# A change to a kernel

A Trainium2 kernel in raw Bass. Each change is traced through the code before it is run; then its result is given, and at the end why.

## The inputs

From the reference program:

~~~python
D_MODEL = 1024
BATCH = 1
SEQ = 512
DEPTH = 1
D_CONV = D_MODEL
CONV_K = 3
HEAD_DIM = 64
N_HEADS = D_MODEL // HEAD_DIM
N_KV_HEADS = 4
GROUP = N_HEADS // N_KV_HEADS
D_ATTN = N_HEADS * HEAD_DIM
D_KV = N_KV_HEADS * HEAD_DIM
WINDOW = 128
BLOCK = 128
ROPE_THETA = 10000.0
D_FF = 2816
N_MOD = 9
EPS = 1e-6
ADA_INIT = 0.5
NEG_INF = -1e30
IN_SPLITS = [D_CONV, D_CONV, D_CONV, D_ATTN, D_KV, D_KV, D_MODEL, D_MODEL]
IN_OFFSETS = [int(o) for o in np.cumsum(IN_SPLITS)[:-1]]
D_IN = int(sum(IN_SPLITS))
MEM_LEN = 256
MIX_WIDTH = D_MODEL
HGRN_WIDTH = MIX_WIDTH // 2
MLSTM_WIDTH = MIX_WIDTH - HGRN_WIDTH
HGRN_HEADS = 4
HGRN_HEAD_DIM = HGRN_WIDTH // HGRN_HEADS
MLSTM_HEADS = 4
MLSTM_HEAD_DIM = MLSTM_WIDTH // MLSTM_HEADS
CONV_WIDTH = 5
XATTN_HEADS = 4
XATTN_HEAD_DIM = D_MODEL // XATTN_HEADS
D_FF_2 = 4 * D_MODEL
CHUNK = 64
NORM_EPS = 1e-6
MLSTM_FGATE_BIAS = 3.0
D_IN_2 = 5 * HGRN_WIDTH + 4 * MLSTM_WIDTH + 4 * MLSTM_HEADS
_drawn_inputs = setup_inputs
def setup_inputs(seed=0):
    out = dict(first_inputs(seed))
    for name, value in second_inputs(seed + 1).items():
        if name != "x":
            out[name + "_2"] = value
    return out
def setup_inputs(seed=0):
    import zlib
    import numpy as np
    out = dict(_drawn_inputs(seed))
    spreads = {}
    factors = {'g_ffn1': 5.853,
     'sinks': 8.0,
     'g_ffn2': 6.203,
     'norm_xattn_2': 8.0,
     'norm_mem_2': 7.83,
     'hgrn_norm_2': 2.776,
     'mlstm_conv_b_2': 8.0,
     'mlstm_norm_2': 3.161,
     'norm_mlp_2': 6.451}
    for name, (base, spread) in spreads.items():
        noise = np.random.default_rng([zlib.crc32(name.encode()), seed]).standard_normal(out[name].shape)
        drawn = base * np.exp(spread * noise) if base else spread * noise
        out[name] = __import__('jax').numpy.asarray(drawn.astype(out[name].dtype))
    for name, factor in factors.items():
        out[name] = (out[name] * factor).astype(out[name].dtype)
    return out
~~~

## The kernel

This version passes the check below. Parts that the changes do not touch are left out, as marked.

~~~python
import math
from contextlib import ExitStack
import numpy as np
import concourse.bass as bass
from concourse import mybir
ALU = mybir.AluOpType
ACT = mybir.ActivationFunctionType
AX_X = mybir.AxisListType.X
F32 = mybir.dt.float32
F32R = mybir.dt.float32r
U8 = mybir.dt.uint8
P = 128
S = 512
D = 1024
DC = D // P
NB = S // P
# ... lines 17 to 30 left out
MLP_PARTS = 4
SCORE_SCALE = HD ** -0.5
XATTN_SCALE = (D // NH2) ** -0.5
# ... lines 34 to 45 left out
V_GATE = V_FFN[1] + V_FFN_LEN
# ... lines 47 to 51 left out
V_MLP = V_XO + DC
V_END = V_MLP + 2 * MLP_PARTS * DC
# ... lines 54 to 78 left out
N_MEM, N_FFN1, N_MIX, N_FFN2, N_FINAL, N_XATTN, N_MLP, N_OUT, N_MIX2 = range(9)
GAIN = {N_FFN1: 0, N_MIX: 1, N_FFN2: 2, N_FINAL: 3, N_MIX2: 4, N_MEM: 5, N_XATTN: 6, N_MLP: 7, N_OUT: 8}
# ... lines 81 to 89 left out
CON, N_CON = columns(("ident", P), ("ones", P), ("rot", P), ("tri", 2 * P), ("win", 2 * P), ("sel", 8 * P))
SUM, NEG_MAX, SINK, DEN, RDEN, ROW_MAX = range(6)
def build(nc, x_in, mem_in, vec_in, con_in, rope_in, mask_in, w8_in, w6_in, out):
    with ExitStack() as ctx:
        def sb(name, shape, dt=F32):
            return ctx.enter_context(nc.sbuf_tensor(name, shape, dt))
        def sem(name):
            return ctx.enter_context(nc.semaphore(name))
        bank = [ctx.enter_context(nc.psum_tensor(f"bank{i}", [P, S], F32)) for i in range(8)]
        raw = [sb(f"raw{i}", [P, DC * P]) for i in range(4)]
        whi = [sb(f"whi{i}", [P, DC * P], F32R) for i in range(2)]
        wlo = [sb(f"wlo{i}", [P, DC * P], F32R) for i in range(2)]
        xT = sb("xT", [P, DC, S])
        hhi = sb("hhi", [P, DC, S], F32R)
        hlo = sb("hlo", [P, DC, S], F32R)
        ghi = sb("ghi", [P, DC, S], F32R)
        glo = sb("glo", [P, DC, S], F32R)
        mem_hi = ghi[:, 0:4, :].rearrange("p c (a t) -> p (c a) t", t=MEM)
        mem_lo = glo[:, 0:4, :].rearrange("p c (a t) -> p (c a) t", t=MEM)
# ... lines 109 to 115 left out
        eps_col = sb("eps_col", [P, 1])
# ... lines 117 to 124 left out
        square = [sb(f"square{i}", [P, S]) for i in range(2)]
        square_sum = sb("square_sum", [P, S])
        rstd = sb("rstd", [P, S])
# ... lines 128 to 172 left out
        ml_h = (gate_in[1][:], square_sum[:])
# ... lines 174 to 181 left out
        xv = place(2, D)
# ... lines 183 to 190 left out
        ones = con[:, CON["ones"]:CON["ones"] + P]
# ... lines 192 to 201 left out
        small_in, con_landed, mask_landed = sem("small_in"), sem("con_landed"), sem("mask_landed")
        rope_in_s = sem("rope_landed")
        x_landed = sem("x_landed")
        mem_landed = sem("mem_landed")
        xvT_done, xv_done, kv_out, kv_in = sem("xvT_done"), sem("xv_done"), sem("kv_out"), sem("kv_in")
        landed = [sem(f"landed{i}") for i in range(4)]
        w_hi = sem("w_hi")
        w_split = sem("w_split")
        unit_done = sem("unit_done")
        evac = [sem(f"evac{i}") for i in range(2)]
        ada_step = sem("ada_step")
        ada_done = sem("ada_done")
        cact_ready = sem("cact_ready")
        setup_v = sem("setup_v")
        setup_a = sem("setup_a")
        mods_done = sem("mods_done")
        sq_done, sq_added, sum_done = sem("sq_done"), sem("sq_added"), sem("sum_done")
        rstd_ln, rstd_done = sem("rstd_ln"), sem("rstd_done")
        normed_done, h_hi, h_ready = sem("normed_done"), sem("h_hi"), sem("h_ready")
        op_src, op_hi, op_ready = sem("op_src"), sem("op_hi"), sem("op_ready")
        rot_done, rope_mul, rope_done = sem("rot_done"), sem("rope_mul"), sem("rope_done")
        vT_done, vtok_done = sem("vT_done"), sem("vtok_done")
        conv_step, pad_done = sem("conv_step"), sem("pad_done")
        score_done, masked, row_max, neg_max = sem("score_done"), sem("masked"), sem("row_max"), sem("neg_max")
        sink_sum, exp_done, den_done, rden_done = sem("sink_sum"), sem("exp_done"), sem("den_done"), sem("rden_done")
        prob_done, turned, turned_out = sem("prob_done"), sem("turned"), sem("turned_out")
        pv_done, pv_out, x_half = sem("pv_done"), sem("pv_out"), sem("x_half")
        gated = sem("gated")
        gate_chain, acol_done = sem("gate_chain"), sem("acol_done")
        sig_done, fk_done = sem("sig_done"), sem("fk_done")
        lev_done, lev_taken, decay, sc_taken = sem("lev_done"), sem("lev_taken"), sem("decay"), sem("sc_taken")
        o2_done, hsq_done, hsum_done, hln_done, hrs_done, hnorm_t = (
            sem("o2_done"), sem("hsq_done"), sem("hsum_done"), sem("hln_done"), sem("hrs_done"), sem("hnorm_t"))
        tap_done, qk_done = sem("tap_done"), sem("qk_done")
        rows_exp, rows_out, neg_m_in, em_in = sem("rows_exp"), sem("rows_out"), sem("neg_m_in"), sem("em_in")
        pair_done, dm_done, s_exp, s_done = sem("pair_done"), sem("dm_done"), sem("s_exp"), sem("s_done")
        nd_done, abs_done, ml_step = sem("nd_done"), sem("abs_done"), sem("ml_step")
# ... lines 239 to 245 stand in the diff
                return eng.wait_ge(x_landed, 16)
            if n == N_MEM:
                return eng.wait_ge(mem_landed, 16)
            v = {N_MIX: V_MIX - DC, N_FFN2: V_WO, N_FINAL: V_GATE - DC, N_XATTN: V_WO2, N_MLP: V_XO,
                 N_OUT: V_END - DC}[n] + c
            eng.wait_ge(evac[v % 2], v // 2 + 1)
        def norm_src(n, c):
            return memT[:, c, :] if n == N_MEM else xT[:, c, :]
        def width(n):
            return MEM if n == N_MEM else S
        NORMED_AT = {N_MEM: 0, N_FFN1: 0, N_MIX: 8, N_FFN2: 16, N_FINAL: 24, N_XATTN: 32, N_MLP: 32, N_OUT: 32}
        def gain_col(n, c):
            return gscale[:, GAIN[n] * DC + c:GAIN[n] * DC + c + 1]
        H_AT = {N_MEM: 0, N_FFN1: 8, N_MIX: 16, N_FFN2: 24, N_MIX2: 32, N_XATTN: 40, N_MLP: 48}
# ... lines 260 to 293 left out
        def _(sp):
# ... lines 295 to 298 left out
            user = {raw_of(v): (w_split, v + 1) for v in range(V_END)}
# ... lines 300 to 311 left out
            for part, kc in enumerate(FF_PARTS):
# ... lines 313 to 317 left out
                with sp.Fori(1, kc // 2) as i:
                    for k in range(4):
                        sp.wait_ge(w_split, v0 + k - 1 + 4 * i)
# ... lines 321 to 328 left out
            def run(v0, v1, w0, kc=DC):
                for k in range(4):
                    load_at(raw_of(v0 + k), w0 + k, kc)
                if v1 - v0 >= 8:
                    with sp.Fori(1, (v1 - v0) // 4) as i:
                        for k in range(4):
                            sp.wait_ge(w_split, v0 + k - 3 + 4 * i)
# ... lines 336 to 342 left out
            run(V_XQ, V_END, kv0 + 2 * DC)
            sp.wait_ge(stored, 16 * DC)
        @block.gpsimd
        def _(pool):
# ... lines 347 to 349 left out
            pool.dma_start(xT[:], x_in).then_inc(x_landed, 16)
# ... lines 351 to 371 left out
            for n in range(N_OUT + 1):
# ... lines 373 to 387 left out
                for c in range(1, DC - 1):
                    pool.wait_ge(sq_done, DC * n + c + 1)
                    if c > 1:
                        pool.wait_ge(sq_added, (DC - 2) * n + c - 1)
                    nc.gpsimd.tensor_tensor(square_sum[:, 0:w], square_sum[:, 0:w], square[c % 2][:, 0:w],
                                            ALU.add).then_inc(sq_added, 1)
                    if n == N_FINAL:
# ... lines 395 to 397 left out
                        nc.gpsimd.tensor_tensor(fsq_sum, fsq_sum, fsq[c % 2], ALU.add).then_inc(fsq_added, 1)
        @block.scalar
        def _(act):
            nxt = [0]
            def split(v, dv=0, u=None, du=0):
# ... lines 403 to 405 left out
                if v >= 2 or not isinstance(dv, int):
                    act.wait_ge(unit_done, v - 1 + 4 * dv)
                nc.scalar.activation(whi[v % 2][:, 0:kc * P], raw[u % 4][:, 0:kc * P], ACT.Copy).then_inc(w_hi, 1)
            def split_next(v):
                if nxt[0] <= v + 1 < V_END:
                    split(v + 1)
                    nxt[0] = v + 2
            def norm_square(n, c):
# ... lines 414 to 417 left out
                if c > 2:
                    act.wait_ge(sq_added, (DC - 2) * n + c - 2)
                dst = square_sum if c == 0 else square[c % 2]
                nc.scalar.activation(dst[:, 0:w], norm_src(n, c), ACT.Square).then_inc(sq_done, 1)
            def norm_stats(n, start=0, second=None):
                w = width(n)
                if second is not None:
                    split(second)
                    nxt[0] = second + 1
                for c in range(start, DC):
                    norm_square(n, c)
                stats(n)
            def stats(n):
                root, src = (mem_rstd, bank[4][:, 0:MEM]) if n == N_MEM else (rstd[:], bank[4][:])
                act.wait_ge(sum_done, n + 1)
                if NORMED_AT[n] > 0:
                    act.wait_ge(normed_done, NORMED_AT[n])
                nc.scalar.activation(root, src, ACT.Ln, bias=eps_col[:, 0:1], scale=1.0 / D).then_inc(rstd_ln, 1)
                act.wait_ge(rstd_ln, n + 1)
                nc.scalar.activation(root, root, ACT.Exp, scale=-0.5).then_inc(rstd_done, 1)
            def scaled_hi(n, c):
                x_ready(act, n, c)
                scale = fin_mix[:, 0, c:c + 1] if n == N_FINAL else gain_col(n, c)
                nc.scalar.activation(h_out(n, c)[0], norm_src(n, c), ACT.Identity, bias=zero_col[:, 0:1],
                                     scale=scale).then_inc(h_hi, 1)
            def shifted_hi(n, c):
                act.wait_ge(normed_done, NORMED_AT[n] + c + 1)
                nc.scalar.activation(hhi[:, c, :], normed[c % 2][:], ACT.Identity, bias=shift(n, c)).then_inc(h_hi, 1)
# ... lines 446 to 448 left out
            def operand_hi(j, c):
                nc.scalar.activation(ghi[:, c, :], opnd[j % 2][:], ACT.Copy).then_inc(op_hi, 1)
            def evacuate(v, out_ap, func, bias=None, scale=1.0, n=S):
                b = bank[v % 2][:, 0:n]
                if bias is None:
                    nc.scalar.activation(out_ap, b, func, scale=scale).then_inc(evac[v % 2], 1)
                else:
                    nc.scalar.activation(out_ap, b, func, bias=bias, scale=scale).then_inc(evac[v % 2], 1)
            def swiglu(f):
                base, j0 = V_FFN[f], J_FFN[f]
                for part, kc in enumerate(FF_PARTS):
                    v0, j1 = base + 24 * part, j0 + 8 * part
                    def body(i, last):
                        ru = 2 if f == 0 else 1
                        for k in range(2):
# ... lines 464 to 472 left out
                            elif not last:
# ... lines 474 to 477 left out
                            if isinstance(i, int):
                                g = slice(2 * i + k, 2 * i + k + 1)
# ... lines 480 to 482 left out
                            nc.scalar.activation(ghi[:, g, :], opnd[k][:].unsqueeze(1), ACT.Copy).then_inc(op_hi, 1)
                    body(0, False)
                    with act.Fori(1, kc // 2 - 1) as i:
# ... lines 486 to 497 left out
            nc.scalar.activation(lbt[:, 1, :], lbt[:, 0, :], ACT.Exp).then_inc(setup_a, 1)
# ... lines 499 to 540 left out
            def step_exp(i, S_, n_keys_lo, sink):
                act.wait_ge(neg_max, i + 1)
                for hh in range(4):
                    ins = nc.scalar.activation(S_[i % 2][:, hh, n_keys_lo:], S_[i % 2][:, hh, n_keys_lo:], ACT.Exp,
                                               bias=stat[:, i % 2, NEG_MAX, hh:hh + 1],
# ... lines 546 to 594 left out
            for c in range(DC):
# ... lines 596 to 598 left out
                nc.scalar.activation(ghi[:, c, :], qT[:, c, :], ACT.Copy).then_inc(op_hi, 1)
# ... lines 600 to 609 left out
            norm_stats(N_FFN2, DC - 1, V_FFN[1] + 1)
# ... lines 611 to 616 left out
            nc.scalar.activation(rstd[:], bank[4][:], ACT.Ln, bias=eps2_col[:, 0:1], scale=1.0 / D).then_inc(fr_ln, 1)
            act.wait_ge(sum_done, N_FINAL + 1)
            nc.scalar.activation(square_sum[:], bank[5][:], ACT.Ln, bias=eps_col[:, 0:1],
                                 scale=1.0 / D).then_inc(rstd_ln, 1)
            act.wait_ge(fr_ln, 1)
            nc.scalar.activation(rstd[:], rstd[:], ACT.Exp, scale=-0.5).then_inc(fr_done, 1)
            act.wait_ge(rstd_ln, N_FINAL + 1)
            nc.scalar.activation(square_sum[:], square_sum[:], ACT.Exp, scale=-0.5).then_inc(rstd_done, 1)
# ... lines 625 to 628 left out
            nc.scalar.activation(row["z"][0:8, :], row["z"][0:8, :], ACT.Identity,
                                 bias=vcol("b_gate", 1, 8)).then_inc(gate_chain, 1)
            nc.scalar.activation(row["ig"][0:8, :], row["ig"][0:8, :], ACT.Identity,
                                 bias=vcol("b_gate", 0, 8)).then_inc(gate_chain, 1)
# ... lines 633 to 635 left out
            nc.scalar.activation(row["t"][0:8, :], row["t"][0:8, :], ACT.Exp, scale=-1.0).then_inc(gate_chain, 1)
            act.wait_ge(gate_chain, 4)
            nc.scalar.activation(row["t"][0:8, :], row["t"][0:8, :], ACT.Ln, bias=1.0).then_inc(gate_chain, 1)
# ... lines 639 to 649 left out
            def group_unit(v):
                if v < V_ML:
# ... lines 652 to 655 left out
                    if k in (1, 2):
                        f, kk, bnd = s[f"f{k - 1}"], s[f"k{k - 1}"], 4 * (k - 1) + h
                        nc.scalar.activation(kk, f, ACT.Sigmoid, bias=neg_b_in[:, col:col + 1],
                                             scale=-1.0).then_inc(sig_done, 1)
                        nc.scalar.activation(f, f, ACT.Sigmoid, bias=b_in(col)).then_inc(sig_done, 1)
                        act.wait_ge(sig_done, 4 * h + 2 * k - 1)
                        nc.scalar.activation(kk, kk, ACT.Identity, bias=zero_col[:, 0:1],
                                             scale=lbs[:, 1, bnd:bnd + 1]).then_inc(fk_done, 1)
                        act.wait_ge(sig_done, 4 * h + 2 * k)
                        nc.scalar.activation(f, f, ACT.Identity, bias=lbs[:, 0, bnd:bnd + 1],
                                             scale=lbs[:, 1, bnd:bnd + 1]).then_inc(unit_in, 1)
                    else:
                        dst, func = unit_dst(v), ACT.Identity if k == 3 else ACT.Silu
                        nc.scalar.activation(dst, dst, func, bias=b_in(col)).then_inc(unit_in, 1)
                else:
# ... lines 671 to 674 left out
                    nc.scalar.activation(dst, dst, func, bias=b_in(col)).then_inc(unit_in, 1)
# ... lines 676 to 678 left out
            def silu_qk(h, k):
                act.wait_ge(tap_done, 10 * h + 5 * k + 5)
                nc.scalar.activation(ml_qk[h % 2][k], ml_qk[h % 2][k], ACT.Silu,
                                     bias=vcol("mconv_b", 4 * k + h)).then_inc(qk_done, 1)
# ... lines 683 to 688 left out
            def decays(h):
# ... lines 690 to 692 left out
                for b in range(NB):
                    for dr in range(2):
                        t0, t1, at_ = s_range(dr, b)
                        bias = acol[:, dr, b, 4 * dr + h:4 * dr + h + 1]
                        d = at_ + b * P - t0
                        ins = nc.scalar.activation(sT[h % 2][:, d:d + P], ml_dm[:, dr, b * P:(b + 1) * P], ACT.Exp, bias=bias)
                        lo, hi = ((b + 1) * P, S) if dr == 0 else (0, b * P)
                        if lo < hi:
                            ins = nc.scalar.activation(sT[h % 2][:, at_ + lo - t0:at_ + hi - t0], neg_m[:, dr, lo:hi], ACT.Exp,
                                                       bias=bias)
                    ins.then_inc(s_exp, 1)
            def head_square(src):
                nc.scalar.activation(square[0][:], src, ACT.Square).then_inc(hsq_done, 1)
            def head_rstd(h):
                act.wait_ge(hsum_done, h + 1)
                nc.scalar.activation(square[1][:], bank[4][:], ACT.Ln, bias=eps_col[:, 0:1],
                                     scale=1.0 / P).then_inc(hln_done, 1)
                act.wait_ge(hln_done, h + 1)
                nc.scalar.activation(square[1][:], square[1][:], ACT.Exp, scale=-0.5).then_inc(hrs_done, 1)
            def head_hi(h):
                act.wait_ge(op_src, h + 1)
                nc.scalar.activation(ghi[:, h, :], opnd[h % 2][:], ACT.Copy).then_inc(op_hi, 1)
# ... lines 715 to 724 left out
            for h, units in unit_groups():
                for sl, v in enumerate(units):
# ... lines 727 to 734 left out
                    if sl == 1 and h == 0:
                        act.wait_ge(gate_chain, 14)
                        for r0 in (64, 96):
                            nc.scalar.activation(gate_rows[r0:r0 + 8, :], gate_rows[r0:r0 + 8, :], ACT.Exp).then_inc(rows_exp, 1)
# ... lines 739 to 805 left out
            for c in range(DC + 4):
# ... lines 807 to 815 left out
                if c >= 5 and c % 2 == 1:
                    act.wait_ge(pv_out, 16 + (c - 5) // 2 + 1)
                    for e in range(2):
                        nc.scalar.activation(ghi[:, c - 5 + e, :], xq[:, c - 5 + e, :], ACT.Copy).then_inc(op_hi, 1)
# ... lines 820 to 826 left out
            def mlp(i, last):
                for c in range(DC):
                    v = V_MLP + c
                    split(v + 1, 4 * i, raw_of(v + 1), 4 * i)
                    if c == 0 and isinstance(i, int) and i == 0:
                        stats(N_MLP)
                    act.wait_ge(evac[v % 2], v // 2 + 1 + 8 * i)
                    act.wait_ge(op_ready, J_MLP + c - 1 + DC * i)
                    nc.scalar.activation(opnd[c % 2][:], gate_in[c % 2][:], ACT.Square).then_inc(op_src, 1)
                    act.wait_ge(op_src, 8 + c + 1 + DC * i)
                    nc.scalar.activation(ghi[:, c, :], opnd[c % 2][:], ACT.Copy).then_inc(op_hi, 1)
                for c in range(DC):
                    v = V_MLP + DC + c
                    if c < DC - 1 or not last:
                        split(v + 1, 4 * i, raw_of(v + 1), 4 * i)
                    if last and c > 0:
                        norm_square(N_OUT, c - 1)
            mlp(0, False)
# ... lines 845 to 854 stand in the diff
            def split(v, dv=0):
                kc = chunks_of(v)
                u = raw_of(v)
                dve.wait_ge(w_hi, v + 1 + 4 * dv)
                nc.vector.tensor_tensor(wlo[v % 2][:, 0:kc * P], raw[u % 4][:, 0:kc * P],
                                        whi[v % 2][:, 0:kc * P].bitcast(F32), ALU.subtract).then_inc(w_split, 1)
            def split_next(v):
                if nxt[0] <= v + 1 < V_END:
                    split(v + 1)
                    nxt[0] = v + 2
            def stt(out_ap, in0, scalar, in1, op0, op1):
                return nc.vector.scalar_tensor_tensor(out=out_ap, in0=in0, scalar=scalar, in1=in1, op0=op0, op1=op1)
            def norm(n):
                dve.wait_ge(rstd_done, n + 1)
                for c in range(DC):
                    if n in H_AT:
                        if c >= 2:
                            shifted_lo(n, c - 2)
                        norm_scale(n, c)
                    else:
                        stt(xT[:, c, :], xT[:, c, :], gain_col(n, c), rstd[:], ALU.mult, ALU.mult).then_inc(normed_done, 1)
                if n in H_AT:
                    shifted_lo(n, DC - 2)
                    shifted_lo(n, DC - 1)
            def norm_scale(n, c):
                dve.wait_ge(h_ready, H_AT[n] + max(c - 1, 0))
                stt(normed[c % 2][:], xT[:, c, :], gain_col(n, c), rstd[:], ALU.mult, ALU.mult).then_inc(normed_done, 1)
            def shifted_lo(n, c):
                dve.wait_ge(h_hi, H_AT[n] + c + 1)
                stt(hlo[:, c, :], normed[c % 2][:], shift(n, c), hhi[:, c, :].bitcast(F32), ALU.add,
                    ALU.subtract).then_inc(h_ready, 1)
            def scaled_lo(n, c):
                scale = fin_mix[:, 0, c:c + 1] if n == N_FINAL else gain_col(n, c)
                dve.wait_ge(h_hi, H_AT[N_MIX2 if n == N_FINAL else n] + c + 1)
                hi, lo = h_out(n, c)
                stt(lo, norm_src(n, c), scale, hi.bitcast(F32), ALU.mult, ALU.subtract).then_inc(h_ready, 1)
            def operand_lo(j, c, src=None, bufs=None):
                hi, lo = bufs or (ghi, glo)
# ... lines 893 to 895 left out
            def residual(v, c, scale=None, dv=0):
                dve.wait_ge(unit_done, v + 1 + 4 * dv)
                if scale is None:
                    ins = nc.vector.tensor_tensor(xT[:, c, :], bank[v % 2][:], xT[:, c, :], ALU.add)
                else:
                    ins = stt(xT[:, c, :], bank[v % 2][:], scale, xT[:, c, :], ALU.mult, ALU.add)
                ins.then_inc(evac[v % 2], 1)
            def ada(a, da=0):
# ... lines 904 to 908 left out
                for c in range(DC):
# ... lines 910 to 912 left out
                    else:
                        dve.wait_ge(ada_step, DC * (a - ADA_HEAD_N) + c + DC * da)
                        ins = stt(acc, w, cact[:, c:c + 1], acc, ALU.mult, ALU.add)
                    ins.then_inc(ada_step, 1)
            def take_mods(a0, a1, upto=None):
                dve.wait_ge(ada_done, upto or a1)
                nc.vector.tensor_tensor(mods[:, a0:a1], bank[7][:, a0:a1], vec[:, VEC["b_ada"] + a0:VEC["b_ada"] + a1],
                                        ALU.add).then_inc(mods_done, 1)
            def swiglu(f):
                base, j0 = V_FFN[f], J_FFN[f]
                for part, kc in enumerate(FF_PARTS):
                    v0, j1 = base + 24 * part, j0 + 8 * part
                    def body(i, last):
                        for k in range(2):
# ... lines 927 to 933 left out
                            elif not last:
# ... lines 935 to 945 left out
                            if isinstance(i, int):
                                g = slice(2 * i + k, 2 * i + k + 1)
                            else:
                                g = bass.ds(2 * i + k, 1)
                            nc.vector.tensor_tensor(glo[:, g, :], opnd[k][:].unsqueeze(1), ghi[:, g, :].bitcast(F32),
                                                    ALU.subtract).then_inc(op_ready, 1)
                    body(0, False)
                    with dve.Fori(1, kc // 2 - 1) as i:
# ... lines 954 to 962 left out
                    for c in range(DC):
# ... lines 964 to 966 left out
                        residual(v + c, c, mod(2 if f == 0 else 8, c))
                        if f == 1 and part == 2:
# ... lines 969 to 971 left out
                            stt(fsq_sum if c == 0 else fsq[c % 2], xT[:, c, :], fin_mix[:, 1, c:c + 1], xT[:, c, :],
# ... lines 973 to 978 left out
            for t, val in ((zero_col, 0.0), (eps_col, EPS), (eps2_col, EPS * EPS)):
# ... lines 980 to 993 left out
            nc.vector.tensor_scalar(lbs[:, 1, :], lbs[:, 0, :], -1.0, 1.0, ALU.mult, ALU.add).then_inc(setup_v, 1)
# ... lines 995 to 1000 left out
            nc.vector.tensor_scalar(fin_mix[:, 1, :], fin_mix[:, 1, :], EPS, None, ALU.add).then_inc(setup_v, 1)
# ... lines 1002 to 1015 left out
            stt(gscale[:, 0:DC], mods[:, DC:2 * DC], 1.0, gain[:, 0:DC], ALU.add, ALU.mult).then_inc(mods_done, 1)
# ... lines 1017 to 1030 left out
            for n in (N_MIX, N_FFN2):
                k = SH[n] + 1
                g = slice(GAIN[n] * DC, (GAIN[n] + 1) * DC)
                stt(gscale[:, g], mods[:, k * DC:(k + 1) * DC], 1.0, gain[:, g], ALU.add, ALU.mult).then_inc(mods_done, 1)
# ... lines 1035 to 1038 left out
            nc.vector.tensor_tensor(level_mask[:], mask_f32[:, 0::2, :], mask_f32[:, 1::2, :], ALU.add).then_inc(pad_done, 1)
            nc.vector.tensor_scalar(tri, tri, BIG, -BIG, ALU.mult, ALU.add)
            split_next(V_MIX)
            norm(N_MIX)
# ... lines 1043 to 1046 left out
            for j in range(10):
# ... lines 1048 to 1059 left out
                nc.vector.tensor_tensor(dst, ra, rb, ALU.add).then_inc(rope_done, 1)
# ... lines 1061 to 1065 left out
            def softmax_first(i, S_, lo, sink, scale):
# ... lines 1067 to 1072 left out
                for a in range(2):
                    src = bank[2 + a][:].rearrange("p (h k) -> p h k", k=2 * P)[:, :, lo:]
                    dst = S_[p][:, 2 * a:2 * a + 2, lo:]
                    if sink:
                        mask = win[:, lo:].unsqueeze(1).to_broadcast([P, 2, 2 * P - lo])
                        stt(dst, src, scale, mask, ALU.mult, ALU.add).then_inc(masked, 1)
                    else:
                        nc.vector.tensor_scalar(dst, src, scale, None, ALU.mult).then_inc(masked, 1)
# ... lines 1081 to 1083 left out
                if sink:
                    g = i // 4
                    stt(stat[:, p, NEG_MAX, :], stat[:, p, ROW_MAX, :], -1.0, neg_sink[:, 4 * g:4 * g + 4], ALU.mult,
                        ALU.min).then_inc(neg_max, 1)
                    dve.wait_ge(neg_max, i + 1)
                    nc.vector.tensor_tensor(stat[:, p, SINK, :], stat[:, p, NEG_MAX, :],
                                            vec[:, VEC["sinks"] + 4 * g:VEC["sinks"] + 4 * g + 4],
                                            ALU.add).then_inc(sink_sum, 1)
# ... lines 1092 to 1094 left out
            def softmax_last(i, S_, lo, sink):
# ... lines 1096 to 1098 left out
                if sink:
                    nc.vector.tensor_tensor(stat[:, p, DEN, :], den, stat[:, p, SINK, :], ALU.add).then_inc(den_done, 1)
# ... lines 1101 to 1138 left out
            def gate_unit(v, base):
                c, k = divmod(v - base, 2)
                split_next(v)
                if k == 1:
# ... lines 1143 to 1147 left out
                    else:
# ... lines 1149 to 1151 left out
                        nc.vector.tensor_tensor(merged[:, c, :], merged[:, c, :], conv_out, ALU.add).then_inc(gated, 1)
# ... lines 1153 to 1180 left out
            def unit_evac(v):
# ... lines 1182 to 1186 left out
                nc.vector.tensor_tensor(unit_dst(v), bank[v % 2][:], rstd[:], ALU.mult).then_inc(evac[v % 2], 1)
            def x_final(c):
                dve.wait_ge(rstd_done, N_FINAL + 1)
                stt(xT[:, c, :], xT[:, c, :], gain_col(N_FINAL, c), square_sum[:], ALU.mult,
                    ALU.mult).then_inc(normed_done, 1)
            scaled_lo(N_FINAL, DC - 1)
            split_next(V_GATE)
            for dr in range(2):
                for t in "qk":
                    for cols in (slice(0, 2), slice(S + 2, S + 4)):
                        ins = nc.vector.memset(ml[dr][t][:, cols], 0.0)
# ... lines 1198 to 1201 left out
            nc.vector.tensor_tensor(R["z"], bank[2][0:8, :], rstd[0:8, :], ALU.mult)
            nc.vector.tensor_tensor(R["ig"], bank[V_GATE % 2][0:8, :], rstd[0:8, :], ALU.mult).then_inc(evac[V_GATE % 2], 1)
# ... lines 1204 to 1212 left out
            link(stt(R["lf"], R["z"], 0.0, R["t"], ALU.min, ALU.subtract))
            for dr in range(2):
# ... lines 1215 to 1219 left out
                link(nc.vector.tensor_tensor_scan(rev(R[f"cum{dr}"]), rev(R["lf"]), rev(R["lf"]), 0.0, ALU.add, ALU.bypass))
# ... lines 1221 to 1223 left out
                link(stt(gate_rows[64 + 32 * dr:72 + 32 * dr, :], R["t"], -1.0, R[f"cum{dr}"], ALU.mult, ALU.subtract))
            def head_out(h, src, gname, gate):
                dve.wait_ge(hrs_done, h + 1)
                stt(normed[0][:], src, vcol(gname, h % NH2), square[1][:], ALU.mult, ALU.mult).then_inc(hnorm_t, 1)
# ... lines 1228 to 1236 left out
            def update(s, m):
                f0, f1 = fsrc(s, 0, m), fsrc(s, 1, m)
                n, blk = S >> (m + 1), 1 << m
                if m < LEVELS:
                    for dr, f in enumerate((f0, f1)):
# ... lines 1242 to 1272 left out
            nc.vector.tensor_scalar(acol[:].rearrange("p a b c -> p (a b c)"), bank[3][:, 0:64], MLSTM_LOG_SCALE, None,
                                    ALU.add).then_inc(acol_done, 1)
            def tap(h, k, j):
# ... lines 1276 to 1282 left out
                else:
                    dve.wait_ge(tap_done, 10 * h + 5 * k + j)
                    ins = stt(dst, src, w, dst, ALU.mult, ALU.add)
                ins.then_inc(tap_done, 1)
            def taps(h, first, last):
                for i in range(first, last):
                    tap(h, *divmod(i, 5))
            def masked_rows(h):
# ... lines 1291 to 1293 left out
                for dr in range(2):
                    nc.vector.tensor_tensor(ml_dm[:, dr, :].rearrange("p (b t) -> p b t", t=P),
                                            neg_m[:, dr, :].rearrange("p (b t) -> p b t", t=P),
                                            tri[:, dr, :].unsqueeze(1).to_broadcast([P, NB, P]), ALU.add).then_inc(dm_done, 1)
# ... lines 1298 to 1305 left out
            def steps(h):
# ... lines 1307 to 1316 left out
                nc.vector.tensor_tensor(ml_h[0], ml_h[0], ml_h[1], ALU.add).then_inc(ml_step, 1)
# ... lines 1318 to 1320 left out
            for h, units in unit_groups():
                s = hg[h % 2]
                for sl, v in enumerate(units):
                    if sl == 0:
                        dve.wait_ge(fk_done, 2 * h + 2)
                        dve.wait_ge(unit_in, 5 * h + 3)
                        nc.vector.tensor_tensor(normed[1][:], s["k0"], s["k1"], ALU.add).then_inc(decay, 1)
# ... lines 1328 to 1400 left out
            for c in range(DC):
# ... lines 1402 to 1404 left out
                residual(V_WO2 + c, c)
# ... lines 1406 to 1410 left out
            for c in range(DC + 4):
                if c < DC:
# ... lines 1413 to 1416 left out
                    nc.vector.tensor_tensor(xq[:, c, :], bank[v % 2][:], rstd[:], ALU.mult).then_inc(evac[v % 2], 1)
# ... lines 1418 to 1426 left out
            for c in range(DC):
# ... lines 1428 to 1430 left out
                residual(V_XO + c, c)
            scaled_lo(N_MLP, DC - 1)
            def mlp(i, last):
                for c in range(DC):
                    v = V_MLP + c
                    split(v + 1, 4 * i)
                    dve.wait_ge(unit_done, v + 1 + 16 * i)
                    dve.wait_ge(op_src, 8 + c - 1 + DC * i)
                    if c == 0 and isinstance(i, int) and i == 0:
                        dve.wait_ge(rstd_done, N_MLP + 1)
                    stt(gate_in[c % 2][:], bank[v % 2][:], 0.0, rstd[:], ALU.max, ALU.mult).then_inc(evac[v % 2], 1)
                    dve.wait_ge(op_hi, J_MLP + c + 1 + DC * i)
                    nc.vector.tensor_tensor(glo[:, c, :], opnd[c % 2][:], ghi[:, c, :].bitcast(F32),
                                            ALU.subtract).then_inc(op_ready, 1)
                for c in range(DC):
# ... lines 1446 to 1457 stand in the diff
                kc = chunks_of(v)
                hi, lo = src
                pe.wait_ge(w_split, v + 1 + 4 * dv)
                if v >= 2 or not isinstance(dv, int):
                    pe.wait_ge(evac[v % 2], v // 2 + 2 * dv)
                wh, wl = whi[v % 2], wlo[v % 2]
                dst = bank[v % 2][:, 0:n]
                for c in range(kc):
                    if first is not None:
                        pe.wait_ge(first[0], first[1] + c + 1)
                    ws = slice(c * P, (c + 1) * P)
                    nc.tensor.matmul(dst, wh[:, ws], hi[:, c, :], start=c == 0, stop=False)
                    nc.tensor.matmul(dst, wh[:, ws], lo[:, c, :], start=False, stop=False)
                    ins = nc.tensor.matmul(dst, wl[:, ws], hi[:, c, :], start=False, stop=c == kc - 1)
                ins.then_inc(unit_done, 1)
            def unit_pair(v, src, first):
                hi, lo = src
                pe.wait_ge(w_split, v + 2)
# ... lines 1476 to 1478 left out
                for k in range(DC + 2):
                    for u, c in ((v, k), (v + 1, k - 2)):
# ... lines 1481 to 1484 left out
                        ws = slice(c * P, (c + 1) * P)
                        wh, wl, dst = whi[u % 2], wlo[u % 2], bank[u % 2]
                        nc.tensor.matmul(dst[:], wh[:, ws], hi[:, c, :], start=c == 0, stop=False)
                        nc.tensor.matmul(dst[:], wh[:, ws], lo[:, c, :], start=False, stop=False)
                        ins = nc.tensor.matmul(dst[:], wl[:, ws], hi[:, c, :], start=False, stop=c == DC - 1)
                        if c == DC - 1:
                            ins.then_inc(unit_done, 1)
            def unit_part(v, src, c0, c1, first=None):
                hi, lo = src
                if c0 == 0:
                    pe.wait_ge(w_split, v + 1)
                    pe.wait_ge(evac[v % 2], v // 2)
                wh, wl, dst = whi[v % 2], wlo[v % 2], bank[v % 2]
                for c in range(c0, c1):
                    if first is not None:
                        pe.wait_ge(first[0], first[1] + c + 1)
                    ws = slice(c * P, (c + 1) * P)
                    nc.tensor.matmul(dst[:], wh[:, ws], hi[:, c, :], start=c == 0, stop=False)
                    nc.tensor.matmul(dst[:], wh[:, ws], lo[:, c, :], start=False, stop=False)
                    ins = nc.tensor.matmul(dst[:], wl[:, ws], hi[:, c, :], start=False, stop=c == DC - 1)
                if c1 == DC:
                    ins.then_inc(unit_done, 1)
            def running(n):
                for _ in range(n):
                    nc.tensor.matmul(bank[5][:, 0:P], ones, rot, start=True, stop=True)
            H, G, M = (hhi, hlo), (ghi, glo), (mem_hi, mem_lo)
            def ada(a, da=0):
                pe.wait_ge(ada_step, DC * (a - ADA_HEAD_N + 1) + DC * da)
                col = slice(a + da, a + da + 1) if isinstance(da, int) else bass.ds(a + da, 1)
                nc.tensor.matmul(bank[7][:, col], ada_acc[a % 4], ones[:, 0:1], start=True,
                                 stop=True).then_inc(ada_done, 1)
            def norm_sum(n):
                b = bank[5 if n == N_FINAL else 4][:, 0:width(n)]
                pe.wait_ge(sq_added, (DC - 2) * (n + 1))
                nc.tensor.matmul(b, ones, square_sum[:, 0:width(n)], start=True, stop=False)
                pe.wait_ge(sq_done, DC * (n + 1))
                nc.tensor.matmul(b, ones, square[1][:, 0:width(n)], start=False, stop=True).then_inc(sum_done, 1)
            def swiglu(f):
                base, j0 = V_FFN[f], J_FFN[f]
                n = (N_FFN1, N_FFN2)[f]
                for part, kc in enumerate(FF_PARTS):
# ... lines 1526 to 1539 left out
                    with pe.Fori(1, kc // 2) as i:
# ... lines 1541 to 1564 left out
            for c in range(DC):
                ada_head(2 * c)
                ada_head(2 * c + 1)
                if c == 1:
                    pe.wait_ge(con_landed, 16)
                    norm_sum(N_MEM)
                if c == 6:
                    norm_sum(N_FFN1)
# ... lines 1573 to 1578 left out
            norm_sum(N_MIX)
# ... lines 1580 to 1637 left out
            for i in range(16):
                scores(i)
                for a, v in enumerate(slot_units(i)):
# ... lines 1641 to 1654 left out
            norm_sum(N_FFN2)
            running(20)
            swiglu(1)
            def gate_rows_of(dst, off):
                wh, wl = whi[V_GATE % 2], wlo[V_GATE % 2]
                for c in range(DC):
                    pe.wait_ge(h_ready, H_AT[N_MIX2] + c + 1)
                    ws = slice(c * P + off, c * P + off + 8)
                    nc.tensor.matmul(dst[0:8, :], wh[:, ws], hhi[:, c, :], start=c == 0, stop=False)
                    nc.tensor.matmul(dst[0:8, :], wh[:, ws], hlo[:, c, :], start=False, stop=False)
                    ins = nc.tensor.matmul(dst[0:8, :], wl[:, ws], hhi[:, c, :], start=False, stop=c == DC - 1)
                return ins
            pe.wait_ge(w_split, V_GATE + 1)
# ... lines 1668 to 1670 left out
            nc.tensor.matmul(bank[4][:], ones, fsq_sum, start=True, stop=False)
            pe.wait_ge(fsq_done, DC)
            nc.tensor.matmul(bank[4][:], ones, fsq[1], start=False, stop=True).then_inc(fsum_done, 1)
            norm_sum(N_FINAL)
# ... lines 1675 to 1696 left out
            def hg_item(h, z):
# ... lines 1698 to 1733 left out
                for k, (lhs, rhs) in enumerate(todo):
# ... lines 1735 to 1747 left out
            def head_sum(h):
# ... lines 1749 to 1751 left out
                nc.tensor.matmul(bank[4][:], ones, square[0][:], start=True, stop=True).then_inc(hsum_done, 1)
            for h, units in unit_groups():
                for sl, v in enumerate(units):
# ... lines 1755 to 1772 left out
            def num_den(h, b):
# ... lines 1774 to 1781 left out
                last = b == NB - 1
                for dr in range(2):
                    t0, t1, at_ = s_range(dr, b)
                    for lhs, dst in ((v, bank[6 + dr]), (ones, bank[(5, 3)[dr]])):
# ... lines 1786 to 1788 left out
                        ins = nc.tensor.matmul(dst[:, t0 + own:t1], lhs, sT[h % 2][:, at_ + own:at_ + t1 - t0], start=b == 0,
                                               stop=last)
                    if last:
# ... lines 1792 to 1861 left out
            norm_sum(N_XATTN)
            unit_part(V_XQ, H, 5, DC, first=(h_ready, H_AT[N_XATTN]))
            for c in range(DC + 4):
# ... lines 1865 to 1876 left out
                            ins = nc.tensor.matmul(bank[2 + n // 2][:, (n % 2) * 2 * P:(n % 2 + 1) * 2 * P],
                                                   xq[:, 2 * hh + e, n * P:(n + 1) * P], xk[:, 2 * hh + e, :],
                                                   start=e == 0, stop=e == 1)
                    ins.then_inc(score_done, 1)
                if c >= 3 and c % 2 == 1 and c < DC + 3:
                    turn_probs(16 + (c - 3) // 2, x_prob, range(2))
                if c >= 4 and c % 2 == 0:
                    hh = c // 2 - 2
                    pe.wait_ge(turned_out, 16 + hh + 1)
                    pe.wait_ge(pv_out, 16 + hh)
                    for e in range(2):
                        for kb in range(2):
                            ins = nc.tensor.matmul(bank[6 + e][:], xv[:, kb, (2 * hh + e) * P:(2 * hh + e + 1) * P],
                                                   x_probT[:, kb, :], start=kb == 0, stop=kb == 1)
# ... lines 1891 to 1900 stand in the diff
            unit_part(V_MLP, H, 5, DC, first=(h_ready, H_AT[N_MLP]))
            for c in range(1, DC):
# ... lines 1903 to 1911 stand in the diff
    con[i, CON["ident"] + i] = 1
    con[:, CON["ones"]:CON["ones"] + P] = 1
    for half in (0, HD):
        k = half + np.arange(HD // 2)
        con[k + HD // 2, CON["rot"] + k] = -1
        con[k, CON["rot"] + k + HD // 2] = 1
    con[:, CON["tri"]:CON["tri"] + P] = i[:, None] <= i[None, :]
    con[:, CON["tri"] + P:CON["tri"] + 2 * P] = i[:, None] >= i[None, :]
    diff = P + i[:, None] - np.arange(2 * P)[None, :]
    con[:, CON["win"]:CON["win"] + 2 * P] = np.where((diff >= 0) & (diff < P), 0, -1e30)
    for base in (0, 32, 64, 96):
        for r in range(8):
            con[base + r, CON["sel"] + r * P:CON["sel"] + (r + 1) * P] = 1
    mask = np.zeros((P, 2 * LEVELS, P), np.float32)
# ... lines 1926 to 1942 left out
def pack(a):
# ... lines 1944 to 1954 left out
    for part, (gu, down) in enumerate(swiglu(a["w1_gu"][0], a["w1_down"][0])):
# ... lines 1956 to 1964 left out
    b, c, u, q, k, v, zc, za = np.split(w_in, np.cumsum([D, D, D, D, 256, 256, D]), axis=1)
# ... lines 1966 to 1968 left out
    for gu, down in swiglu(a["w2_gu"][0], a["w2_down"][0]):
        w8.append(gu)
        (w8 if down.shape[2] == D else w6).append(down)
    w_in = a["w_in_2"][0]
    gates = np.zeros((D, P), np.float32)
    gates[:, :16] = w_in[:, 36 * P:]
    t = tiles(w_in[:, :36 * P]).reshape(9, 4, P, D)
    w8 += [tiles(gates), t[:5].transpose(1, 0, 2, 3).reshape(-1, P, D), t[5:].transpose(1, 0, 2, 3).reshape(-1, P, D),
           tiles(a["w_out_2"][0]), tiles(a["w_xkv_2"][0]), tiles(a["w_xq_2"][0]), tiles(a["w_xo_2"][0])]
    up = tiles(a["w_up_2"][0])
    for part in range(MLP_PARTS):
        w8 += [up[part * DC:(part + 1) * DC], tiles(a["w_down_2"][0][part * D:(part + 1) * D])]
    return np.concatenate(w8), np.concatenate(w6)
def pack_vectors(a):
    def cols(x):
# ... lines 1984 to 1988 left out
    for name, x in (("c", cols(a["c"])), ("b_ada", cols(a["b_ada"])), ("gain", cols(np.concatenate(gains))),
                    ("conv_w", cols(a["conv_w"])), ("b_in", cols(b_in[:36 * P])),
                    ("b_gate", b_in[36 * P:].reshape(2, 8).T), ("lb", cols(a["hgrn_lb_logits_2"])),
                    ("hgrn_g", cols(a["hgrn_norm_2"])), ("mconv_w", cols(a["mlstm_conv_w_2"])),
                    ("mconv_b", cols(a["mlstm_conv_b_2"])), ("mlstm_g", cols(a["mlstm_norm_2"])),
# ... lines 1994 to 1996 left out
def kernel(**inputs):
# ... lines 1998 to 2009 left out
    return np.ascontiguousarray(y.transpose(2, 1, 0)).reshape(1, S, D)
~~~

## The check

Each version is built for the chip and then run in the instruction-level simulator with its race detector on. The run must end, and the outputs must be finite and agree with the reference within bounds. A version can fail by a data race, a semaphore race, a deadlock, NaN or inf, wrong values, a read of memory that it has not written, or a refusal by the build. The simulator fills memory that was never written with NaN and refuses most reads of bytes that still belong to an earlier tile. The race detector takes semaphore waits and drains, with what follows from them, as order. Queue order serves between TensorE's matmuls and transposes, except in the row-tile case below; on another engine it does not order a compute instruction's write after an earlier compute instruction's read, whatever the distance. It also counts as data races, when nothing orders them, two engines on one PSUM bank and 32-partition quadrant, reads included; two matmuls from different row tiles of one tiling mode into one bank and quadrant; and two Pool instructions in which different Q7 cores both read or both write the same 16 partitions, the cores being counted from each operand's start partition. A wait on an engine's compute instruction covers its earlier compute instructions. Most reads of SBUF or PSUM bytes last written under another tensor's name are refused, padding included.

## Change 1, to the kernel above

~~~diff
--- before.py
+++ after.py
@@ -239,7 +239,11 @@
         fsq_done, fsq_added, fsum_done, fr_ln, fr_done = (
             sem("fsq_done"), sem("fsq_added"), sem("fsum_done"), sem("fr_ln"), sem("fr_done"))
         unit_in = sem("unit_in")
+        half_done, half_in, half_sq, half_sum, half_ln, half_root = (
+            sem("half_done"), sem("half_in"), sem("half_sq"), sem("half_sum"), sem("half_ln"), sem("half_root"))
         out_v, stored = sem("out_v"), sem("stored")
+        HALF = (slice(0, S // 2), slice(S // 2, S))
+        half_bank = (bank[(V_END - 1) % 2], bank[V_END % 2])
         block = ctx.enter_context(nc.Block())
         def x_ready(eng, n, c):
             if n == N_FFN1:
@@ -845,10 +849,19 @@
             with act.Fori(1, MLP_PARTS - 1) as i:
                 mlp(i, False)
             mlp(MLP_PARTS - 1, True)
-            norm_stats(N_OUT, DC - 1)
-            for c in range(DC):
-                act.wait_ge(normed_done, NORMED_AT[N_OUT] + c + 1)
-                act.dma_start(out[:, c, :], xT[:, c, :]).then_inc(stored, 16)
+            act.wait_ge(sq_added, (DC - 2) * N_OUT + DC - 3)
+            for hf, cols in enumerate(HALF):
+                act.wait_ge(half_in, hf + 1)
+                nc.scalar.activation(square[1][:, cols], xT[:, DC - 1, cols], ACT.Square).then_inc(half_sq, 1)
+                act.wait_ge(half_sum, hf + 1)
+                nc.scalar.activation(rstd[:, cols], bank[4 + hf][:, cols], ACT.Ln, bias=eps_col[:, 0:1],
+                                     scale=1.0 / D).then_inc(half_ln, 1)
+                act.wait_ge(half_ln, hf + 1)
+                nc.scalar.activation(rstd[:, cols], rstd[:, cols], ACT.Exp, scale=-0.5).then_inc(half_root, 1)
+            for hf, cols in enumerate(HALF):
+                for c in range(0, DC, 2):
+                    act.wait_ge(normed_done, NORMED_AT[N_OUT] + DC * hf + c + 2)
+                    act.dma_start(out[:, c:c + 2, cols], xT[:, c:c + 2, cols]).then_inc(stored, 16)
         @block.vector
         def _(dve):
             nxt = [0]
@@ -1446,12 +1459,22 @@
                     v = V_MLP + DC + c
                     if c < DC - 1 or not last:
                         split(v + 1, 4 * i)
-                    residual(v, c, dv=4 * i)
+                        residual(v, c, dv=4 * i)
             mlp(0, False)
             with dve.Fori(1, MLP_PARTS - 1) as i:
                 mlp(i, False)
             mlp(MLP_PARTS - 1, True)
-            norm(N_OUT)
+            for hf, cols in enumerate(HALF):
+                x = xT[:, DC - 1, cols]
+                dve.wait_ge(half_done, hf + 1)
+                nc.vector.tensor_tensor(x, half_bank[hf][:, cols], x, ALU.add).then_inc(half_in, 1)
+            for hf, cols in enumerate(HALF):
+                dve.wait_ge(half_root, hf + 1)
+                if hf == 0:
+                    dve.wait_ge(half_in, 2)
+                for c in range(DC):
+                    stt(xT[:, c, cols], xT[:, c, cols], gain_col(N_OUT, c), rstd[:, cols], ALU.mult,
+                        ALU.mult).then_inc(normed_done, 1)
         @block.tensor
         def _(pe):
             def unit(v, src, dv=0, n=S, first=None):
@@ -1891,10 +1914,10 @@
                     ins.then_inc(pv_done, 1)
             for c in range(DC):
                 unit(V_XO + c, G, first=(op_ready, J_XO) if c == 0 else None)
-            def mlp(i):
+            def mlp(i, last=False):
                 for c in range(DC):
                     unit(V_MLP + c, H, 4 * i)
-                for c in range(DC):
+                for c in range(DC - 1 if last else DC):
                     unit(V_MLP + DC + c, G, 4 * i, first=(op_ready, J_MLP + DC * i) if c == 0 else None)
             unit_part(V_MLP, H, 0, 5, first=(h_ready, H_AT[N_MLP]))
             norm_sum(N_MLP)
@@ -1903,9 +1926,34 @@
                 unit(V_MLP + c, H)
             for c in range(DC):
                 unit(V_MLP + DC + c, G, first=(op_ready, J_MLP) if c == 0 else None)
-            with pe.Fori(1, MLP_PARTS) as i:
+            with pe.Fori(1, MLP_PARTS - 1) as i:
                 mlp(i)
-            norm_sum(N_OUT)
+            mlp(MLP_PARTS - 1, True)
+            def half_part(hf, c0, c1):
+                v = V_END - 1
+                wh, wl, dst = whi[v % 2], wlo[v % 2], half_bank[hf][:, HALF[hf]]
+                for c in range(c0, c1):
+                    ws = slice(c * P, (c + 1) * P)
+                    nc.tensor.matmul(dst, wh[:, ws], ghi[:, c, HALF[hf]], start=c == 0, stop=False)
+                    nc.tensor.matmul(dst, wh[:, ws], glo[:, c, HALF[hf]], start=False, stop=False)
+                    ins = nc.tensor.matmul(dst, wl[:, ws], ghi[:, c, HALF[hf]], start=False, stop=c == DC - 1)
+                if c1 == DC:
+                    ins.then_inc(half_done, 1)
+            def half_sums(hf):
+                dst = bank[4 + hf][:, HALF[hf]]
+                pe.wait_ge(sq_added, (DC - 2) * (N_OUT + 1))
+                nc.tensor.matmul(dst, ones, square_sum[:, HALF[hf]], start=True, stop=False)
+                pe.wait_ge(half_sq, hf + 1)
+                nc.tensor.matmul(dst, ones, square[1][:, HALF[hf]], start=False, stop=True).then_inc(half_sum, 1)
+            pe.wait_ge(w_split, V_END)
+            v = V_END - 1
+            pe.wait_ge(evac[v % 2], v // 2)
+            half_part(0, 0, DC)
+            pe.wait_ge(evac[(v - 1) % 2], (v - 1) // 2 + 1)
+            half_part(1, 0, DC // 2)
+            half_sums(0)
+            half_part(1, DC // 2, DC)
+            half_sums(1)
 def constants():
     con = np.zeros((P, N_CON), np.float32)
     i = np.arange(P)
~~~

### Trace

1. The hunks in the diff's order.
 - Declarations: six semaphores `half_*`, `HALF` = columns 0:256 and 256:512, and `half_bank` = (`bank[(V_END-1)%2]`, `bank[V_END%2]`).
 - Scalar tail: `norm_stats(N_OUT, DC-1)` becomes half-width Square, Ln and Exp on `square[1]`, `rstd`, `bank[4]` and `bank[5]`. Stores become 8 DMAs of two chunks by 256 columns.
 - Vector `mlp`: `residual` moves under `if c < DC - 1 or not last`. The tail becomes two half residuals, then 16 half scalings of `xT`.
 - Tensor `mlp(i, last)`: drops the final unit when last. The Fori shrinks to i = 1, 2, and i = 3 is unrolled.
 - Tensor tail: `half_part` and `half_sums` replace the last unit and `norm_sum(N_OUT)`.

2. Unit numbering. `V_END = V_MLP + 64`, so V_END and V_MLP share parity. With L = V_END-1, `half_bank[0]` is `bank[L%2]` and `half_bank[1]` is the bank of L-1, for either parity. Weights sit in `whi[L%2]` and `wlo[L%2]`, which `half_part` takes.

3. Unrolled part i = 3 on TensorE: dv = 12 gives `w_split >= v+1+48` and `evac >= v//2+24`. For v = V_MLP+DC+6 the real unit is V_MLP+62 = L-1, so units run through L-1 and `unit_done` ends at V_END-1. The Fori covers parts 1 and 2 and part 0 is explicit, so four parts are covered.

4. Vector in the last part. For c = 0..6 it splits v+1 and then does the residual. At c = 6 it splits L, which brings `w_split` to V_END, the value in `pe.wait_ge(w_split, V_END)`. At c = 7 nothing runs when last. In earlier parts the `if` is true at c = 7, so the split and the residual both remain. No residual is lost except the one the halves replace.

5. Does anyone still wait for the dropped increments? The last `evac` was waited for by `x_ready(N_OUT, 7)`, which is gone. `sq_done` now ends at 8*7+7 = 63, and Pool at n = 7, c = 6 waits for 56+6+1 = 63. Pool's `sq_added` then ends at 48, the value in `half_sums`, (DC-2)*(7+1) = 48. The final `unit_done`, `rstd_done`, `rstd_ln` and `sum_done` for N_OUT have no remaining printed waiter. Printed SP loads use `w_split`, which still reaches V_END.

6. Stores: 2*4*16 = 128 = `16 * DC`, the final SP wait. `normed_done` stands at 32 before the tail, since `x_final` adds 8 onto 24 and the scaled norms add none. Scalar waits for 32+8*hf+c+2: 34, 36, 38, 40, then 42 to 48. The 16 stt instructions raise it to 48, and each DMA waits for both of its chunks. Half 1 writes columns 256:512 while the half 0 DMAs read 0:256, so no bytes are shared.

7. Bank reuse before the last unit. `evac[L%2] >= L//2`: unit L-2 of that parity leaves (L-2)//2+1 = L//2, so its reader has finished. For `half_bank[1]`, `evac[(L-1)%2] >= (L-1)//2+1` is exactly the residual of unit L-1. TensorE therefore cannot overwrite or collide with that DVE read. Operands: the first down unit waited for `op_ready` per c over all eight chunks, which covers `ghi` and `glo`.

8. Accumulation flags. `half_part(0)` starts at c = 0 and stops at c = 7 in its own bank. `half_part(1, 0, 4)` leaves a group open in `half_bank[1]` while `half_sums(0)` starts one in bank 4. PSUM's `first_mm`, as the Trainium skill has it, clears only the bank written, so the open group survives. c = 4..7 then continue with start False. The 256-column outputs fit one bank.

9. Banks 4 and 5: are older readers finished? `half_sums` waits for `sq_added >= 48`, which follows Scalar's square 6. That is after every earlier Scalar read, including `stats(N_MLP)` on bank 4 and the N_FINAL Ln on bank 5. Earlier Vector readers of these banks precede the residual awaited through `evac`. During Ln of half 0 on bank 4, TensorE writes only `half_bank[1]` and bank 5, and DVE reads only `half_bank[1]`, after its wait for `half_done` 2. No second engine is on bank 4, and `half_done` 2 orders the two on `half_bank[1]`.

10. Could the interleaving deadlock?
 - TensorE finishes `half_part(0)` (`half_done` 1), does c = 0..3 of half 1, and then blocks on `half_sq` 1.
 - Vector adds half 0 (`half_in` 1) and waits for `half_done` 2.
 - Scalar squares half 0 and waits for `half_sum` 1. TensorE gives it, then finishes half 1 (`half_done` 2) and waits for `half_sq` 2.
 - Scalar does Ln and Exp (`half_root` 1). Vector gives `half_in` 2, Scalar squares half 1, TensorE gives `half_sum` 2, and `half_root` 2 follows.
 The wait on `evac` of L-1 also closes: that residual needs the split of L, which needs `unit_done` V_END-2 from unit L-2, already issued.

11. `square[1]`: square 5 used it, and Pool's add for c = 5 is the fifth of n = 7, giving 42+5 = 47. Scalar waits for (DC-2)*7+8-3 = 47. Square of half 1 writes columns 256:512, and TensorE has read 0:256 by the `half_sum` 1 that Scalar waited for. These are disjoint.

12. `rstd`: the old wait on `normed_done` 32 is gone. Its last readers are the Vector stt instructions in `mlp`, which precede the half residual, and Scalar waits for `half_in` 1 before its Ln. Exp waits for `half_ln`. Vector reads each half after its `half_root`. Ln of half 1 beside the Vector read of half 0 touches other columns.

13. `xT` chunk 7: the half residual reads what part 2's residual wrote on the same engine. Queue order would not suffice, but `half_done` follows TensorE's wait on an `evac` from a later Vector instruction, so the order stands. The scaling of chunk 7 waits for `half_in` 2 plus `half_root`. That covers Vector's own writes and Scalar's square read. Chunks 0..6 were read by squares before `half_root` 1, and their residuals precede `half_in`.

14. Legality. The half residual has one PSUM input and one SBUF input, both at partition 0. Square, Ln and Exp are already used here. The DMA partition dimension stays first at 128, with 256 contiguous elements. Each new semaphore has one incrementing engine.

15. Same arithmetic: the same products in the same k order per column, and `gain_col(N_OUT)`, `eps_col` and scale 1/D are unchanged.

16. Weighing. No fault was found. The riskiest access is TensorE's write of half 1 into the bank of unit L-1, and `pe.wait_ge(evac[(v - 1) % 2], (v - 1) // 2 + 1)` closes it. Leftover doubt lies in unprinted lines and in how finely column-disjoint accesses to `xT`, `rstd` and `square[1]` are told apart. The forecast is a pass.

Verdict before the run: it passes the check (chance of passing: 88 in 100).

### Result

The version passed the check. It also gave the right result on a Trainium2 chip.

## Why change 1 passed

A near version failed with a data race:

~~~text
PsumBankConflict: PSUM bank conflict (core 0): PE WRITE(bank1) and the earlier DVE READ(bank1) both use PSUM bank 1, partitions 0-31, and nothing orders them: the earlier instruction is DVE instruction #1922 and engine PE is only synchronized with DVE instructions through #1921.
Prior Instruction I-7679 : DVE TensorTensor wait:S[unit_done]>=352 out=[dt.float32@xT_set+3072:[[4096, 128], [1, 512]]] in=[dt.float32@bank1_set:[[512, 128], [1, 512]], dt.float32@xT_set+3072:[[4096, 128], [1, 512]]] op=AluOpType.add  update:S[evac1]++1
[cut]
~~~

From that version to this one:

~~~diff
--- before.py
+++ after.py
@@ -1947,7 +1947,8 @@
                 nc.tensor.matmul(dst, ones, square[1][:, HALF[hf]], start=False, stop=True).then_inc(half_sum, 1)
             pe.wait_ge(w_split, V_END)
-            for b in range(2):
-                pe.wait_ge(evac[b], (V_END - 1 - b) // 2)
+            v = V_END - 1
+            pe.wait_ge(evac[v % 2], v // 2)
             half_part(0, 0, DC)
+            pe.wait_ge(evac[(v - 1) % 2], (v - 1) // 2 + 1)
             half_part(1, 0, DC // 2)
             half_sums(0)
~~~

The place most easily broken is `half_bank[1]`, `bank[V_END % 2]`. It is the bank that unit V_END-2 filled, and TensorE writes it while Vector may still be reading that unit in `residual`.

The message gives the numbers. The reader waits for `unit_done` 352 and adds into xT at 3072, which is chunk 6. `residual` waits for v+1, so the unit is 351 = V_END-2, V_END is 353, and the bank is 1. Its residual raises `evac[1]` to 351//2+1 = 176.

The near version's loop asked `evac[1]` for only (353-1-1)//2 = 175. That value is met by the residual of unit 349. TensorE's wait on `w_split` for V_END reaches further, to Vector's split of unit 352, which the code issues just before the residual of unit 351. That still leaves TensorE one Vector instruction short, as "only synchronized with DVE instructions through #1921" says of #1922.

Here `pe.wait_ge(evac[(v - 1) % 2], (v - 1) // 2 + 1)` asks for 176. The other bank needs no extra count: unit 352 reuses bank 0 after unit 350, and `v // 2` = 176 is that residual's value. The message and the Trainium skill's PSUM page agree on the deciding rule: two engines on one bank and quadrant must be ordered. The code fixes the count.

The trace in hindsight. The forecast was right. Step 7 decided it: `evac[(L-1)%2] >= (L-1)//2+1` is "exactly the residual of unit L-1", and with L = 352 that is 176, one above the near version's 175. Steps 2 and 3 gave the parity and unit numbering it needs. The pass settles, for the simulator, the doubt in step 16 about column-disjoint accesses to `xT`, `rstd` and `square[1]`. The right result on the chip is a separate observation. No deciding step rested on left-out lines.

To carry over. When a change splits a unit over both PSUM banks of an alternating pair, recompute the evacuation count for each bank separately: the bank just used by the preceding unit needs that unit's own evacuation, one more than the count that unit itself waited for.
